# A change to a kernel

A Trainium2 kernel in Tile. Each change is traced through the code before it is run; then its result is given, and at the end why.

## The inputs

From the reference program:

~~~python
D_MODEL = 1024
BATCH = 1
SEQ = 256
DEPTH = 1
SB_HEADS = 8
SB_HEAD_DIM = 64
SB_WIDTH = SB_HEADS * SB_HEAD_DIM
SB_BLOCK = 128
GLA_HEADS = 4
GLA_DK = 64
GLA_DV = 128
GLA_KW = GLA_HEADS * GLA_DK
GLA_VW = GLA_HEADS * GLA_DV
GLA_RANK = 16
GLA_TAU = 16.0
GLA_CHUNK = 64
D_FF = 2816
CONV_WIDTH = 3
EPS = 1e-6
IN_SIZES = (SB_WIDTH, SB_WIDTH, SB_WIDTH,
            GLA_KW, GLA_KW, GLA_VW, GLA_VW,
            GLA_RANK,
            D_MODEL, D_MODEL)
IN_TOTAL = sum(IN_SIZES)
D_POOL = D_MODEL // 2
POOL_WINDOWS = (2, 4, 8, 16)
N_POOL_GROUPS = len(POOL_WINDOWS)
POOL_GROUP_DIM = D_POOL // N_POOL_GROUPS
V_HEAD_DIM = 64
N_HEADS = (D_MODEL // 2) // V_HEAD_DIM
D_ATTN = N_HEADS * V_HEAD_DIM
D_MIX = D_POOL + D_ATTN
QK_NOPE_DIM = 64
QK_ROPE_DIM = 32
QK_DIM = QK_NOPE_DIM + QK_ROPE_DIM
Q_LORA_RANK = D_MODEL // 4
KV_LORA_RANK = D_MODEL // 8
ROPE_THETA = 10000.0
Q_BLOCK = 128
D_IN_PROJ = D_POOL + Q_LORA_RANK + KV_LORA_RANK + QK_ROPE_DIM
N_EXPERTS = 32
def setup_inputs(seed=0):
    out = dict(first_inputs(seed))
    for name, value in second_inputs(seed + 1).items():
        if name != "x":
            out[name + "_2"] = value
    return out
def setup_inputs(seed=0):
    import zlib
    import numpy as np
    out = dict(_drawn_inputs(seed))
    spreads = {}
    factors = {'b_gate': 2.955, 'conv_b': 3.005, 'b_gate_up_2': 8.0, 'b_down_2': 8.0, 'b_router_2': 3.091}
    for name, (base, spread) in spreads.items():
        noise = np.random.default_rng([zlib.crc32(name.encode()), seed]).standard_normal(out[name].shape)
        drawn = base * np.exp(spread * noise) if base else spread * noise
        out[name] = __import__('jax').numpy.asarray(drawn.astype(out[name].dtype))
    for name, factor in factors.items():
        out[name] = (out[name] * factor).astype(out[name].dtype)
    return out
~~~

## The kernel

This version passes the check below. Parts that the changes do not touch are left out, as marked.

~~~python
from contextlib import ExitStack
import numpy as np
import concourse.bass as bass
import concourse.tile as tile
from concourse import mybir
F32 = mybir.dt.float32
F32R = mybir.dt.float32r
BF16 = mybir.dt.bfloat16
I32 = mybir.dt.int32
U32 = mybir.dt.uint32
AF = mybir.ActivationFunctionType
OP = mybir.AluOpType
AX = mybir.AxisListType
PSUM = bass.MemoryType.PSUM
PE = mybir.EngineType.PE
P = 128
T = 256
D = 1024
DC = 8
NF = 22
NE = 32
CAP = 64
EPS = 1e-6
NEG = -1.0e30
RING_A = 3
RING_B = 2
RING_C = 6
RING = RING_A + RING_B + RING_C
QSCALE = 96.0 ** -0.5
ALPHA = 1.702
LIMIT = 7.0
VEC = {}
# ... lines 33 to 38 left out
NVEC = _n
CST = {}
# ... lines 41 to 45 left out
NCST = _n
# ... lines 47 to 52 left out
TWO_PI = 6.283185307179586
MAGIC = 12582912.0
PI_LO = 3.1415925
TWO_PI_PARTS = (6.28125, 0.0019350051879882812, 3.0199159795074593e-07)
W_IN_ORDER = (("gqk", 1536), ("gv", 2048), ("sbq", 0), ("sbk", 512), ("sbv", 1024), ("gr", 2560),
# ... lines 58 to 61 left out
    def put(name, v):
        a, b = CST[name]
        c[:, a:b] = v
    put("suf", np.where(i[:, None] >= i[None, :], -1.0, 0.0))
    same = (i[:, None] // 64) == (i[None, :] // 64)
# ... lines 67 to 141 left out
def build(nc, tc, a, out, dump=lambda name, ap: None, upto=99):
    ctx = ExitStack()
    mm = nc.tensor.matmul
    act = nc.scalar.activation
    vtt = nc.vector.tensor_tensor
    vts = nc.vector.tensor_scalar
    stt = nc.vector.scalar_tensor_tensor
    with ctx:
        enter = ctx.enter_context
        enter(tc.manual_schedule(engines={PE, mybir.EngineType.SP}))
        cp = enter(tc.tile_pool(name="cp", bufs=1))
        ring = [enter(tc.tile_pool(name="ra", bufs=RING_A))] * RING_A
        aux = enter(tc.tile_pool(name="aux", bufs=4, space=PSUM))
        front = ExitStack()
        fenter = front.enter_context
        mmp = fenter(tc.tile_pool(name="mm", bufs=4, space=PSUM))
        hl = fenter(tc.tile_pool(name="hl", side="right", bufs=3))
        fc = fenter(tc.tile_pool(name="fc", side="right", bufs=1))
        rs = fenter(tc.tile_pool(name="rs", side="right", bufs=1))
        phase = ExitStack()
        ctx.push(phase)
        def table(name, after=None):
            phase.close()
            with tc.issue_after(after.ins) if after else ExitStack():
                pre = tc.keep_in_program_order(nc.scalar.preload_act_table_set(name))
            phase.enter_context(tc.issue_after(pre.ins if hasattr(pre, "ins") else pre))
        LNEXP = "natural_log_exp_and_others"
        table(LNEXP)
        def load(pool, name, shape, ap, rows=P):
            t = pool.tile(shape, F32, name=name)
            nc.sync.dma_start(out=t if rows == P else t[0:rows, :], in_=ap)
            return t
        def ring_tile():
            ring.append(ring.pop(0))
            return ring[-1].tile([P, 4096], F32, name="w")
        def wload(ap, n=4096):
            t = ring_tile()
            nc.sync.dma_start(out=t[:, :n], in_=ap)
            return t
        def eload(i):
            t = ring_tile()
            cuts = (0, 4096) if i < 6 * NE - 4 else (0, 2048, 4096) if i < 6 * NE - 1 else (0, 2048, 3072, 4096)
            for p, q in zip(cuts, cuts[1:]):
                nc.sync.dma_start(out=t[:, p:q], in_=a["wexp"][i // 6, i % 6, :, p:q])
            return t
        def bank(pool, name):
            return pool.tile([P, 512], F32, name=name)
        xs = ExitStack()
        xp = xs.enter_context(tc.tile_pool(name="xp", side="right", bufs=1))
        xT = xp.tile([P, DC, T], F32, name="xT")
# ... lines 192 to 200 left out
        def vec(name, j=0, n=1):
            s = VEC[name][0]
            return vecs[:, s + j:s + j + n]
        def const(name):
            s, e = CST[name]
            return cst[:, s:e]
        def const2(name):
            s, e = CS2[name]
            return cst2[:, s:e]
        ident = const2("ident")
        ones = cp.tile([P, P], F32, name="ones")
        nc.vector.memset(ones, 1.0)
        nones = fc.tile([P, P], F32, name="nones")
        nc.vector.memset(nones, -1.0)
        def rstd(ps, n, name, y=None):
            u = rs.tile([P, T], F32, name="rs_u")
            l = rs.tile([P, T], F32, name="rs_l")
            if y is None:
                y = rs.tile([P, T], F32, name=name)
# ... lines 220 to 227 left out
        def split(src, n, name="", pool=None):
            shape = [P, n]
            hi = (pool or hl).tile(shape, F32R, name=name + "hi")
            lo = (pool or hl).tile(shape, F32R, name=name + "lo")
            act(hi, src, AF.Copy)
            vtt(lo, src, hi[:].bitcast(F32), op=OP.subtract)
            return hi, lo
        def split3(src, k, n):
            hi = hl.tile([P, 1024], F32R, name="hi")
            lo = hl.tile([P, 1024], F32R, name="lo")
            hv = hi[:].rearrange("p (k n) -> p k n", k=k)
            lv = lo[:].rearrange("p (k n) -> p k n", k=k)
            act(hv, src, AF.Copy)
            vtt(lv, src, hv.bitcast(F32), op=OP.subtract)
            return hv, lv
        def unit_b(ps, hv, lv, xh, xl, nk, start=True, stop=True):
            for k in range(nk):
                mm(ps, hv[:, k, :], xh[:, k, :], start=start and k == 0, stop=False, skip_group_check=True)
                mm(ps, hv[:, k, :], xl[:, k, :], start=False, stop=False, skip_group_check=True)
            for k in range(nk):
                mm(ps, lv[:, k, :], xh[:, k, :], start=False, stop=stop and k == nk - 1, skip_group_check=True)
# ... lines 249 to 279 left out
        def run(gen):
            for _ in gen:
                pass
        def fill(gens, n):
            for _ in range(n):
                while gens:
                    try:
                        next(gens[0])
                        break
                    except StopIteration:
                        gens.pop(0)
        def colsum(sq, nk, ps, start=True, stop=True):
            for k in range(nk):
                mm(ps, ones, sq[:, k, :], start=start and k == 0, stop=stop and k == nk - 1, skip_group_check=True)
        sq = xp.tile([P, DC, T], F32, name="sq")
        xh = xp.tile([P, DC, T], F32R, name="xh")
        xl = xp.tile([P, DC, T], F32R, name="xl")
# ... lines 297 to 304 left out
        ap1 = ats.enter_context(tc.tile_pool(name="ap1", side="right", bufs=1))
        tp = ats.enter_context(tc.tile_pool(name="tp", side="right", bufs=2))
# ... lines 307 to 309 left out
        def s2():
            return ap1.tile([P, 512], F32, name="s2", bufs=3)
        wt = {}
        for j, (name, _) in enumerate(W_IN_ORDER):
            wt[name] = (lambda j=j: wload(a["win"][j].rearrange("p k n -> p (k n)")))
        gqk = ap1.tile([P, 4, T], F32, name="gqk")
        gq, gk = gqk[:, 0:2, :], gqk[:, 2:4, :]
        vv = ap1.tile([P, 4, 512], F32, name="vv")
        gv, sbv = vv[:, 0:2, :], vv[:, 2:4, :]
        qk = ap1.tile([P, 8, T], F32, name="qk")
        sbq, sbk = qk[:, 0:4, :], qk[:, 4:8, :]
        gr = ap1.tile([P, 4, T], F32, name="gr")
        gates = ap1.tile([P, 16, T], F32, name="gates")
        r0 = rs.tile([P, T], F32, name="r0")
        rcol = fc.tile([P, 2], F32, name="rcol")
        r0b = r0[:].unsqueeze(1).to_broadcast([P, 2, T])
        def ev_cols(dst, scale=None):
            def f(j, ps):
                o, i = dst[:, 2 * j:2 * j + 2, :], ps[:].rearrange("p (a t) -> p a t", a=2)
                if scale is None:
                    vtt(o, i, r0b, op=OP.mult)
                else:
                    stt(o, i, scale, r0b, op0=OP.mult, op1=OP.mult)
            return f
        def ev_gqk(j, ps):
            ev_cols((gq, gk)[j], (0.125, None)[j])(0, ps)
        def ev_rows(dst):
            def f(tt, ps):
                act(dst[:, tt, :], ps, AF.Copy, scale=rcol[:, tt:tt + 1])
            return f
        def later(f):
            yield from f()
# ... lines 342 to 349 left out
        wgs = tuple(ap1.tile([P, DC, 16], F32R, name=n) for n in ("wgh", "wgl"))
# ... lines 351 to 354 left out
        gaT = ap1.tile([16, T], F32, name="gaT")
        vtt(gaT, gaps[:16, :T], r0[0:16, :], op=OP.mult)
        rps = bank(aux, "aux")
        for tt in range(2):
# ... lines 359 to 373 left out
        for tt in range(2):
# ... lines 375 to 378 left out
        ls = ap1.tile([P, 2, 256], F32, name="ls")
        act(t1, aps, AF.Abs)
        act(t1, t1, AF.Exp, scale=-1.0)
# ... lines 382 to 390 left out
        cums = ap1.tile([P, 2, 4, 64], F32, name="ls")
# ... lines 392 to 394 left out
        qdki = ap1.tile([P, 4, T], F32, name="qdki")
        qd, ki = qdki[:, 0:2, :], qdki[:, 2:4, :]
        ke = ap1.tile([P, 2, T], F32, name="ke")
        fl = lambda t: (t if isinstance(t, bass.AP) else t[:]).rearrange("p k t -> p (k t)")
        dec = ap1.tile([P, 2, 4], F32, name="dec")
        act(e1, cumf, AF.Exp)
        vtt(fl(qd), fl(gq), e1, op=OP.mult)
        e2 = s2()
        act(e2, cumf, AF.Exp, scale=-1.0)
        vtt(fl(ki), fl(gk), e2, op=OP.mult)
# ... lines 405 to 409 left out
        vtt(fl(ke), fl(gk), e3, op=OP.mult)
        fill(fillers, 2)
        gm = ap1.tile([P, 1, 128], I32, name="gm")
        nc.vector.tensor_copy(gm[:, 0, :], const("glamask"))
        attT = ap1.tile([P, 2, 4, 128], F32, name="attT")
        nc.gpsimd.memset(attT, 0.0)
        kps = bank(aux, "aux")
        for tt in range(2):
# ... lines 418 to 428 left out
        ket = ap1.tile([P, 2, 2, 128], F32, name="ls")
# ... lines 430 to 445 left out
        S = ap1.tile([P, 3, 2, 128], F32, name="S")
# ... lines 447 to 452 left out
        og = [bank(aux, "aux") for _ in range(2)]
# ... lines 454 to 465 left out
        og_s = ap1.tile([P, 2, 2, T], F32, name="gqk")
        gsq = ap1.tile([P, 2, 512], F32, name="attT")
# ... lines 468 to 475 left out
        gl = ap1.tile([P, 2, 512], F32, name="qdki")
# ... lines 477 to 479 left out
        act(gl, gl, AF.Exp, scale=-0.5)
        vtt(gl[:].rearrange("p a b -> p (a b)"), gl[:].rearrange("p a b -> p (a b)"),
            og_s[:].rearrange("p a b t -> p (a b t)"), op=OP.mult)
        bmask = ap1.tile([P, 128], BF16, name="bmask")
        nc.vector.tensor_copy(bmask, const("sbmask"))
        bid = fc.tile([P, 128], BF16, name="bid")
        nc.vector.tensor_copy(bid, ident)
        sh = ap1.tile([P, 4, T], F32R, name="sh")
        sl = ap1.tile([P, 4, T], F32R, name="sl")
        fill(fillers, 5)
        def sb_z(h):
# ... lines 491 to 498 left out
            l = tp.tile([P, 512], F32, name="t1")[:, :384]
            sp = tp.tile([P, 512], F32, name="t2")[:, :384]
# ... lines 501 to 505 left out
        def sb_c(z, sp):
            suf = const("suf")
            mm(z[:, 0:256], suf, sp[:, 0:256], start=False, stop=False, skip_group_check=True)
            mm(z[:, 128:256], nones, sp[:, 256:384], start=False, stop=False, skip_group_check=True)
            mm(z[:, 256:384], suf, sp[:, 256:384], start=False, stop=True, skip_group_check=True)
            w = tp.tile([P, 512], F32, name="t3")[:, :384]
            act(w, z[:, :384], AF.Exp)
            return w
        def sb_o(h, w, ops):
            o = ops[(h % 2) * 64:(h % 2) * 64 + 64, 0:256]
            mm(o, sbv[:, 0, h * 64:(h + 1) * 64], w[:, 0:256], start=True, stop=False, skip_group_check=True)
            mm(o[:, 128:256], sbv[:, 1, h * 64:(h + 1) * 64], w[:, 256:384], start=False, stop=True,
               skip_group_check=True)
        def sb():
            for p in range(4):
                zz = [sb_z(2 * p + i) for i in range(2)]
                yield
                ww = [sb_c(*v) for v in zz]
                yield
                o = bank(mmp, "mm")
                for i in range(2):
                    sb_o(2 * p + i, ww[i], o)
                act(sh[:, p, :], o[:, :T], AF.Copy)
                vtt(sl[:, p, :], o[:, :T], sh[:, p, :].bitcast(F32), op=OP.subtract)
                yield
# ... lines 531 to 535 left out
        for i, _ in enumerate(sb()):
# ... lines 537 to 541 left out
        posi = ap1.tile([P, T], I32, name="posi")
        nc.gpsimd.dma_start(out=posi, in_=a["pos"].to_broadcast([P, T]))
        rope = const("rope")
        cs = fc.tile([P, T], F32, name="cs")
# ... lines 546 to 560 left out
        bg2 = fc.tile([P, 16], F32, name="bg2")
        vts(bg2, vec("b_gate", 0, 16), 0.5, None, op0=OP.mult)
        ghl = xp.tile([P, DC, T], F32R, name="sq")
# ... lines 564 to 576 left out
        yh = ap1.tile([P, DC, T], F32R, name="vv")
        yl = ap1.tile([P, DC, T], F32R, name="qk")
        wv = [w[:].rearrange("p (k n) -> p k n", k=4) for w in wb]
        for c2 in range(4):
# ... lines 581 to 588 left out
            ya = tp.tile([P, 512], F32, name="t1")
            yb = tp.tile([P, 512], F32, name="t2")
# ... lines 591 to 597 left out
        fh = xp.tile([P, DC, T], F32R, name="xh")
        flo = xp.tile([P, DC, T], F32R, name="xl")
        fg = xp.tile([P, DC, T], F32, name="sq")
# ... lines 601 to 603 left out
        def ev_out(t0):
            def f(j, ps):
# ... lines 606 to 610 left out
                q = tp.tile([P, 2, T], F32, name="t3")
# ... lines 612 to 621 left out
        def ffn_split(w, i):
            v = w[:].rearrange("p (k n) -> p k n", k=DC)
            return zip(*[split3(v[:, :, (2 * i + s) * 128:(2 * i + s + 1) * 128], DC, 128) for s in range(2)])
# ... lines 625 to 631 left out
        ring.extend([enter(tc.tile_pool(name="rb", side="left", bufs=RING_B))] * RING_B)
        tp = xs.enter_context(tc.tile_pool(name="fp", side="right", bufs=2))
        table("gelu_apprx_tanh_and_others")
        acc = [bank(aux, "aux") for _ in range(4)]
        apad = [tp.tile([P, T + 2], F32, name="apad%d" % i, bufs=1) for i in range(2)]
# ... lines 637 to 639 left out
        def ffn_pair(j, hv, lv):
# ... lines 641 to 645 left out
            g = tp.tile([P, T], F32, name="ffg")
            vtt(g, ps[:, T:2 * T], rf, op=OP.mult)
            b = tp.tile([P, T], F32, name="ffb")
# ... lines 649 to 653 left out
            hi = tp.tile([P, T], F32R, name="ffh", bufs=4)
            lo = tp.tile([P, T], F32R, name="ffl", bufs=4)
# ... lines 656 to 658 left out
        def ffn_out(k, hv, lv, cs=range(8), first=False, last=False):
            hi, lo = actq[k]
            for c in cs:
                o = acc[c // 2][:, (c % 2) * T:(c % 2 + 1) * T]
                w1 = hv[:, c * 128:(c + 1) * 128]
                w2 = lv[:, c * 128:(c + 1) * 128]
                mm(o, w1, hi, start=first and c % 2 == 0, stop=False, skip_group_check=True)
                mm(o, w1, lo, start=False, stop=False, skip_group_check=True)
                mm(o, w2, hi, start=False, stop=last, skip_group_check=True)
# ... lines 668 to 692 left out
        bX = enter(tc.tile_pool(name="bX", side="left", bufs=1))
        bx = ExitStack()
        b2x = bx.enter_context(tc.tile_pool(name="b2x", side="left", bufs=1))
        X = bX.tile([P, DC, T], F32, name="X")
        vh = b2x.tile([P, DC, T], F32R, name="vh")
        vl = b2x.tile([P, DC, T], F32R, name="vl")
        gfa = fc.tile([P, DC], F32, name="gfa")
# ... lines 700 to 708 left out
        for c2 in range(4):
            q = tp.tile([P, 2, 2, T], F32, name="nsq", bufs=2)
# ... lines 711 to 714 left out
            for i in range(2):
                q_ = tp.tile([P, T], F32, name=("ffh", "ffl")[i], bufs=4)
                vtt(q_, q[:, i, 0, :], q[:, i, 1, :], op=OP.add)
                sums.append(q_)
        y12 = b2x.tile([P, 2, T], F32, name="y12")
        r1, r12 = y12[:, 0, :], y12[:, 1, :]
        r12b = r12.unsqueeze(1).to_broadcast([P, 2, T])
        def norms():
# ... lines 723 to 726 left out
            u12 = tp.tile([P, 2, T], F32, name="u12", bufs=1)
            l12 = tp.tile([P, 2, T], F32, name="l12", bufs=1)
# ... lines 729 to 741 left out
        def ev_qkv(j, ps):
            if j == 0:
                vtt(qkv["qkl"][:, 0:2, :], ps[:].rearrange("p (a t) -> p a t", a=2), r12b, op=OP.mult)
            else:
                vtt(qkv["qkl"][:, 2, :], ps[:, 0:T], r12, op=OP.mult)
                vtt(qkv["kr"], ps[0:64, T:2 * T], r12[0:64, :], op=OP.mult)
# ... lines 748 to 751 left out
        b2 = front.enter_context(tc.tile_pool(name="b2", side="right", bufs=1))
# ... lines 753 to 759 left out
        wexp = [eload(i) for i in range(RING_A + RING_B - 2)]
        qkl = qkv["qkl"] = b2.tile([P, 3, T], F32, name="qkl")
        kr = qkv["kr"] = b2.tile([64, T], F32, name="kr")
        run(head)
        upad = b2.tile([P, 4, T + 16], F32, name="pa")
        nc.gpsimd.memset(upad[:, :, 0:16], 0.0)
        def ev_u(j, ps):
            vtt(upad[:, 2 * j:2 * j + 2, 16:], ps[:].rearrange("p (a t) -> p a t", a=2), r12b, op=OP.mult)
        ufill = [tile_b(w2s[1], DC, vh, vl, ev_u)]
        fill(ufill, 2)
        q2 = b2.tile([P, 3, T], F32, name="diff")
# ... lines 771 to 774 left out
        ra = b2.tile([P, 2, T], F32, name="pt", bufs=2)
        rb = b2.tile([P, 2, T], F32, name="pt", bufs=2)
# ... lines 777 to 779 left out
        act(rb, rb, AF.Exp, scale=-0.5)
# ... lines 781 to 790 left out
        ps = bank(mmp, "mm")
        mm(ps[64:128, 0:T], const("ksel")[0:64, :], kr, start=True, stop=True)
        krd = b2.tile([P, T], F32, name="krd")
        nc.vector.tensor_copy(krd[64:128, :], ps[64:128, 0:T])
        fill(ufill, 9)
        q4 = b2x.tile([P, 8, T], F32, name="vh")
        k4 = b2x.tile([P, 8, T], F32, name="vl")
        for i in range(2):
            nc.vector.tensor_copy(k4[64:128, 4 * i:4 * i + 4, :], krd[64:128, :].unsqueeze(1).to_broadcast([64, 4, T]))
        V = b2.tile([P, 2, 512], F32, name="V")
# ... lines 801 to 818 left out
        for tt in range(2):
# ... lines 820 to 822 left out
        sA = b2.tile([P, 4, T + 16], F32, name="pb")
        sB = b2.tile([P, 4, T + 16], F32, name="pc")
        W = T + 16
# ... lines 826 to 830 left out
        tmp = b2.tile([P, 4, 16], F32, name="ptmp")
        diff = b2.tile([P, 4, T], F32, name="diff")
        yp = b2.tile([P, 4, T], F32, name="pc")
# ... lines 834 to 839 left out
        q3 = b2.tile([P, 4, T], F32, name="pb")
        mh = b2.tile([P, DC, T], F32R, name="wq")
        ml = b2.tile([P, DC, T], F32R, name="ml")
# ... lines 843 to 864 left out
        bmla = b2.tile([P, 128], BF16, name="bmla")
        nc.vector.tensor_copy(bmla, const("mlamask"))
        def mla_s(h):
# ... lines 868 to 872 left out
            mx = b2.tile([P, 2], F32, name="mx", bufs=3)
# ... lines 874 to 876 left out
            pr = b2.tile([P, 384], F32, name="pr", bufs=3)
            sm = b2.tile([P, 2], F32, name="sm", bufs=3)
# ... lines 879 to 884 left out
        def mla_t(pr):
            ps = bank(mmp, "mm")
            for i in range(3):
                nc.tensor.transpose(ps[:, i * 128:(i + 1) * 128], pr[:, i * 128:(i + 1) * 128], ident)
            pt = b2.tile([P, 384], F32, name="pt", bufs=2)
            nc.scalar.copy(pt, ps[:, 0:384])
            return pt
        def mla_o(p, pts):
            ops = bank(mmp, "mm")
            for st_ in range(2):
                for i in range(2):
                    h = 2 * p + i
                    o = ops[i * 64:i * 64 + 64, 128 * st_:256]
                    mm(o, V[:, st_, h * 64:(h + 1) * 64], pts[i][:, 256 * st_:256 + 128 * st_], start=st_ == 0,
                       stop=st_ == 1, skip_group_check=True)
            act(q3[:, p, :], ops[:, 0:T], AF.Square)
            act(mh[:, 4 + p, :], ops[:, 0:T], AF.Copy, scale=vec("out_attn", p))
            stt(ml[:, 4 + p, :], ops[:, 0:T], vec("out_attn", p), mh[:, 4 + p, :].bitcast(F32),
                op0=OP.mult, op1=OP.subtract)
# ... lines 904 to 918 left out
        def out_part(half, ys, first):
            for k in range(4):
                kc = 4 * half + k
                hi, lo = split(wo2[half][:, k * 1024:(k + 1) * 1024], 1024)
                for tt in range(2):
                    s_ = slice(tt * 128, (tt + 1) * 128)
                    for nh in range(2):
                        n_ = slice(nh * 512, (nh + 1) * 512)
                        for part in range(3):
                            mm(ys[tt][nh], (mh, ml, mh)[part][:, kc, s_], (hi, hi, lo)[part][:, n_],
                               start=first and k == 0 and part == 0, stop=k == 3 and part == 2, skip_group_check=True)
                    yield
        def residual():
            for tt in range(2):
                for c in range(DC):
                    mm(yb[tt][c // 4][:, (c % 4) * 128:(c % 4 + 1) * 128], X[:, c, tt * 128:(tt + 1) * 128], ident,
                       start=c % 4 == 0, stop=False, skip_group_check=True)
                yield
        pm_ = pool_mix()
        hd = heads()
        res = residual()
        outp = [out_part(0, yb, False)]
        next(pm_)
        for step, _ in enumerate(hd):
# ... lines 943 to 947 left out
            if prs_done[0] and len(wexp) < RING_A + RING_B + 1:
                bx.close()
                ring[:0] = [enter(tc.tile_pool(name="rc", side="left", bufs=1))]
# ... lines 951 to 955 left out
        x2m = bX.tile([P, 2, D], F32, name="X")
        x2 = x2m
        for tt in range(2):
# ... lines 959 to 962 left out
        for _ in range(3):
            next(op1)
        sta = bank(mmp, "mm")
        for tt in range(2):
# ... lines 967 to 969 left out
        rt_ = b2.tile([P, 2], F32, name="rt_")
        vts(rt_, sta[:, 0:2], 1.0 / 512, EPS, op0=OP.mult, op1=OP.add)
        act(rt_, rt_, AF.Ln)
        act(rt_, rt_, AF.Exp, scale=-0.5)
        for tt in range(2):
# ... lines 975 to 979 left out
        ring[:0] = [enter(tc.tile_pool(name="rd", side="left", bufs=RING_C - 1))] * (RING_C - 1)
        mo = enter(tc.tile_pool(name="mo", side="right", bufs=1))
        rt = ExitStack()
        rp = rt.enter_context(tc.tile_pool(name="rp", side="right", bufs=1))
        pm = rt.enter_context(tc.tile_pool(name="pm", bufs=4, space=PSUM))
# ... lines 985 to 987 left out
        def token_rstd(name, src, junk):
            ss = mo.tile([P, 2, 2], F32, name="ss")
# ... lines 990 to 992 left out
            u = mo.tile([P, 2], F32, name="tr_u")
            l = mo.tile([P, 2], F32, name="tr_l")
            r = mo.tile([P, 2], F32, name=name)
# ... lines 996 to 1004 left out
        hT = rp.tile([P, 2, DC, 128], F32, name="hT")
        lps = bank(pm, "pm")
        for tt in range(2):
# ... lines 1008 to 1014 left out
        for tt in range(2):
# ... lines 1016 to 1018 left out
        for tt in range(2):
            for nh in range(2):
                mm(y[tt][nh], ident, x2m[:, tt, nh * 512:(nh + 1) * 512], start=True, stop=False, skip_group_check=True)
        rm = token_rstd("rm", lambda tt, nh: x2m[:, tt, nh * 512:(nh + 1) * 512],
                        rp.tile([P, 512], F32, name="junk"))
        lg = rp.tile([P, 2, NE], F32, name="lg")
        for tt in range(2):
            stt(lg[:, tt, :], lps[:, tt * NE:(tt + 1) * NE], rm[:, tt:tt + 1], br, op0=OP.mult, op1=OP.add)
        dump("lg", lg)
        mx = rp.tile([P, 2, 8], F32, name="rmx")
        ix = rp.tile([P, 2, 8], U32, name="rix")
        ixf = rp.tile([P, 2, 4], F32, name="rixf")
        g4 = rp.tile([P, 2, 4], F32, name="g4")
        gs = rp.tile([P, 2], F32, name="gs")
        for tt in range(2):
            nc.vector.max(mx[:, tt, :], lg[:, tt, :])
            nc.vector.max_index(ix[:, tt, :], mx[:, tt, :], lg[:, tt, :])
            vts(g4[:, tt, :], mx[:, tt, 0:4], mx[:, tt, 0:1], None, op0=OP.subtract)
            act(g4[:, tt, :], g4[:, tt, :], AF.Exp, accum_out=gs[:, tt:tt + 1])
        nc.vector.reciprocal(gs, gs)
        nc.vector.tensor_copy(ixf, ix[:, :, 0:4])
        vtt(g4, g4, gs[:].unsqueeze(2).to_broadcast([P, 2, 4]), op=OP.mult)
        oh = rp.tile([P, 8, NE], F32, name="roh")
        og = rp.tile([P, 8, NE], F32, name="rog")
        flat8 = lambda t: t[:].rearrange("p a b -> p (a b)").unsqueeze(2).to_broadcast([P, 8, NE])
        vtt(oh, const2("iota32").unsqueeze(1).to_broadcast([P, 8, NE]), flat8(ixf), op=OP.is_equal)
        vtt(og, oh, flat8(g4), op=OP.mult)
        M = rp.tile([P, 2, NE], F32, name="M")
        G = mo.tile([P, 2, NE], F32, name="G")
        nc.vector.tensor_reduce(M, oh[:].rearrange("p (t k) e -> p t e k", t=2), axis=AX.X, op=OP.add)
        nc.vector.tensor_reduce(G, og[:].rearrange("p (t k) e -> p t e k", t=2), axis=AX.X, op=OP.add)
        ps = bank(pm, "pm")
        uex = const2("uex")
# ... lines 1052 to 1056 left out
        pos = mo.tile([P, 2, NE], F32, name="pos1")
        stt(pos[:].rearrange("p a e -> p (a e)"), ps[:, 0:64], 1.0, M[:].rearrange("p a e -> p (a e)"),
            op0=OP.add, op1=OP.mult)
        cf = mo.tile([1, 3, NE], F32, name="cf")
        over = mo.tile([1, 7], F32, name="over")
        word = mo.tile([1, 7], I32, name="word")
        for b in range(3):
            stt(cf[:, b, :], ps[0:1, 64:96], float((b + 1) * CAP), const2("pow2")[0:1, :], op0=OP.is_gt, op1=OP.mult)
        nc.vector.tensor_reduce(over[:, 0:6], cf[:].rearrange("p b (h e) -> p (b h) e", h=2), axis=AX.X, op=OP.add)
        vtt(over[:, 6:7], over[:, 0:1], over[:, 1:2], op=OP.add)
        nc.vector.tensor_copy(word, over)
        rt.close()
        wk = enter(tc.tile_pool(name="wk", side="right", bufs=1))
        pgu = enter(tc.tile_pool(name="pgu", bufs=1, space=PSUM))
        pg = enter(tc.tile_pool(name="pg", bufs=2, space=PSUM))
        iota = const2("iota")
        def onehots(es, scale, name, block=0, t=None):
            if t is None:
                t = wk.tile([P, 2, len(es) * CAP], F32, name=name)
            for i, e in enumerate(es):
                for tt in range(2):
                    nc.gpsimd.tensor_scalar(t[:, tt, i * CAP:(i + 1) * CAP], iota[:, block * CAP:(block + 1) * CAP],
                                            pos[:, tt, e:e + 1], scale(e, tt), op0=OP.is_equal, op1=OP.mult)
            return t
        def rcol(e, tt):
            return rm[:, tt:tt + 1]
        def gcol(e, tt):
            return G[:, tt, e:e + 1]
        def gather(xg, oh, n, part):
            per = 512 // n
            ps = bank(pg, "tr")
            for j in range(per):
                for tt in range(2):
                    c = part * per + j
                    mm(ps[:, j * n:(j + 1) * n], x2m[:, tt, c * 128:(c + 1) * 128], oh[:, tt, :], start=tt == 0,
                       stop=tt == 1)
            cs_ = slice(part * per, (part + 1) * per)
            vtt(xg[:, cs_, :], ps[:].rearrange("p (a b) -> p a b", a=per),
                gf2[:, cs_].unsqueeze(2).to_broadcast([P, per, n]), op=OP.mult)
        def scatter(og, ot):
            ops = bank(pg, "tr")
            for tt in range(2):
                nc.tensor.transpose(ops[:, tt * 128:(tt + 1) * 128], og[:, tt, :], ident)
            nc.scalar.copy(ot, ops[:, 0:T])
        def hidden(e, xg, wg, wu, um):
            gu = [bank(pgu, "g"), bank(pgu, "u")]
            for i, ws in enumerate((wg, wu)):
                for hf in range(2):
                    q = 32 * (2 * i + hf)
                    mm(gu[i][hf * 64:hf * 64 + 64, :], ident[q:q + 32, q + e:q + e + 1].to_broadcast([32, CAP]),
                       bgu[q:q + 32, :], start=True, stop=False, skip_group_check=True)
                for k in range(DC):
                    for hf in range(2):
                        mm(gu[i][hf * 64:hf * 64 + 64, :], xg[:, k, :],
                           ws[k // 4][:, (k % 4) * D + hf * 512:(k % 4) * D + (hf + 1) * 512],
                           start=False, stop=k == DC - 1, skip_group_check=True)
                t = wk.tile([P, 512], F32, name="sg")
                if i == 0:
                    vts(um, gu[0], LIMIT, None, op0=OP.min)
                    act(t, um, AF.Sigmoid, scale=ALPHA)
                    vtt(um, um, t, op=OP.mult)
                else:
                    vts(t, gu[1], LIMIT, -LIMIT, op0=OP.min, op1=OP.max)
                    stt(um, t, 1.0, um, op0=OP.add, op1=OP.mult)
        def turn(um, at=None):
            ps = bank(pg, "tr")
            for j in range(4):
                nc.tensor.transpose(ps[:, j * 128:(j + 1) * 128], um[:, j * 128:(j + 1) * 128], ident)
            if at is None:
                at = wk.tile([P, 4, 2, CAP], F32, name="sg")
            nc.scalar.copy(at[:], ps[:].rearrange("p (a b c) -> p a b c", a=4, b=2))
            return at
        def down(at, wd):
            ps = bank(pg, "tr")
            for k in range(DC):
                for dh in range(2):
                    mm(ps[dh * 64:dh * 64 + 64, :], at[:, k % 4, k // 4, :],
                       wd[k // 4][:, (k % 4) * D + dh * 512:(k % 4) * D + (dh + 1) * 512],
                       start=k == 0, stop=k == DC - 1, skip_group_check=True)
            return ps
        def down_half(at, wdh):
            ps = bank(pg, "tr")
            for k in range(DC):
                r_ = slice((k % 2) * 64, (k % 2) * 64 + 64)
                mm(ps[r_, :], at[:, k % 4, k // 4, :], wdh[:, k * 512:(k + 1) * 512], start=k < 2, stop=k >= DC - 2,
                   skip_group_check=True)
            return ps
        def over_if(e, block):
            w = words[2 * (block - 1) + e // 16]
            return tc.If(((w >> (e % 16)) & 1) > 0, preferred_fallthrough_block=False)
        def over_hidden(e, w, block=1):
            onehots([e], rcol, "", block, oh_x)
            gather(xg_x, oh_x, CAP, 0)
            hidden(e, xg_x, w[0:2], w[2:4], stash[block - 1])
            if block < 3:
                with over_if(e, block + 1):
                    over_hidden(e, w, block + 1)
        def over_down(e, wd, block=1):
            onehots([e, e], gcol, "", block, og_x)
            scatter(og_x, ot_x)
            st_ = stash[block - 1]
            at_ = turn(st_)
            for dh, ps in enumerate(down_half(at_, w) for w in wd) if e == NE - 1 else ((None, down(at_, wd)),):
                nc.scalar.copy(st_, ps)
                for tt in range(2):
                    for d_ in range(2) if dh is None else (dh,):
                        r_ = slice(d_ * 64, d_ * 64 + 64) if dh is None else slice(0, 128)
                        mm(y[tt][d_], ot_x[r_, tt * 128:(tt + 1) * 128], st_[r_, :], start=False, stop=False,
                           skip_group_check=True)
            if block < 3:
                with over_if(e, block + 1):
                    over_down(e, wd, block + 1)
        def pair_onehots(e):
            return onehots([e, e + 1], rcol, "oh"), onehots([e, e + 1], gcol, "og")
        def combine(ot, ds, tt, rows=slice(0, 128), halves=(0, 1)):
            for dh in halves:
                mm(y[tt][dh], ot[rows, tt * 128:(tt + 1) * 128], ds[rows, dh * 512:(dh + 1) * 512], start=False,
                   stop=False, skip_group_check=True)
        def xg_tile():
            return wk.tile([P, DC, 2 * CAP], F32, name="xg")
        def ot_tile():
            return wk.tile([P, T], F32, name="ot", bufs=2)
        bdn = load(wk, "ds", [P, D], a["bdn"], rows=NE)
        gt = ot_tile()
        oh, og = pair_onehots(0)
        xg = xg_tile()
        for part in range(2):
            gather(xg, oh, 2 * CAP, part)
        ot = ot_tile()
        scatter(og, ot)
        ps = bank(pg, "tr")
        for tt in range(2):
            nc.tensor.transpose(ps[0:NE, tt * 128:(tt + 1) * 128], G[:, tt, :], ident)
        nc.scalar.copy(gt[0:NE, :], ps[0:NE, 0:T])
        pend = None
        for e in range(NE):
            while len(wexp) < 6 * e + 6:
                wexp.append(eload(len(wexp)))
            wg, wu, wd = (wexp[6 * e + 2 * i:6 * e + 2 * i + 2] for i in range(3))
            odd = e % 2
            um = wk.tile([P, 512], F32, name="um")
            if e == NE - 1:
                for nh in range(2):
                    ps = bank(pg, "tr")
                    mm(ps, ones[0:1, :], gfin[0:1, nh * 512:(nh + 1) * 512], start=True, stop=True)
                    nc.scalar.copy(gfin[:, nh * 512:(nh + 1) * 512], ps)
            hidden(e, xg[:, :, odd * CAP:(odd + 1) * CAP], wg, wu, um)
            if e == 0:
                for tt in range(2):
                    for nh in range(2):
                        mm(y[tt][nh], gt[0:NE, tt * 128:(tt + 1) * 128], bdn[0:NE, nh * 512:(nh + 1) * 512], start=False, stop=False,
                           skip_group_check=True)
            while len(wexp) < min(6 * e + 4 + RING, 6 * NE):
                wexp.append(eload(len(wexp)))
            if e == 0:
                at = turn(um)
            elif not odd:
                combine(*pend, 0)
                at = turn(um)
                combine(*pend, 1)
            elif e + 1 < NE:
                oh, og = pair_onehots(e + 1)
                xg = xg_tile()
                gather(xg, oh, 2 * CAP, 0)
                at = turn(um)
                gather(xg, oh, 2 * CAP, 1)
                ot_next = ot_tile()
                scatter(og, ot_next)
            else:
                combine(ot, ds, 0, slice(0, 64))
                at = turn(um, wk.tile([P, 4, 2, 2 * CAP], F32, name="xg")[:, :, :, 0:CAP])
                combine(ot, ds, 1, slice(0, 64))
                ot_last = ot_tile()
                scatter(onehots([e, e], gcol, "og"), ot_last)
            if not odd:
                ds = wk.tile([P, D], F32, name="ds")
            if e < NE - 1:
                ps = down(at, wd)
                for dh in range(2):
                    nc.scalar.copy(ds[odd * 64:odd * 64 + 64, dh * 512:(dh + 1) * 512], ps[dh * 64:dh * 64 + 64, :])
            if e == NE - 2:
                spare = ring_tile()
                stash = [spare[:, i * 512:(i + 1) * 512] for i in range(4)]
                gfin = spare[:, 2048:3072]
                xg_x = spare[:, 3072:3584].rearrange("p (k n) -> p k n", k=DC)
                oh_x = spare[:, 3584:3712].rearrange("p (a n) -> p a n", a=2)
                og_x = spare[:, 3712:3968].rearrange("p (a n) -> p a n", a=2)
                ot_x = stash[3][:, 0:T]
                nc.sync.dma_start(out=gfin[0:1, :], in_=a["gfin"])
                _, any_ = nc.values_load_multi_w_load_instructions(word[:, 6:7], min_val=0, max_val=131070)
                with tc.If(any_[0] > 0, preferred_fallthrough_block=False):
                    _, words = nc.values_load_multi_w_load_instructions(word[:, 0:6], min_val=0, max_val=65535)
                    nc.gpsimd.memset(spare[:, 0:2048], 0.0)
                    wx = [ring_tile() for _ in range(4)]
                    for x in range(NE):
                        with over_if(x, 1):
                            for i in range(4):
                                nc.sync.dma_start(out=wx[i], in_=a["wexp"][x, i])
                            over_hidden(x, wx)
                            for i in range(2):
                                nc.sync.dma_start(out=wx[i], in_=a["wexp"][x, 4 + i])
                            over_down(x, wx[0:2])
            while len(wexp) < min(6 * e + 6 + RING, 6 * NE):
                wexp.append(eload(len(wexp)))
            if odd and e + 1 < NE:
                pend = (ot, ds)
                ot = ot_next
        ds = wk.tile([P, D], F32, name="ds")
        ss = mo.tile([P, 2, 2], F32, name="ss")
        junk = wk.tile([P, 512], F32, name="sg")
        res = [stash[0:2], stash[2:4]]
        table(LNEXP, nc.scalar.copy(ds[:, 0:512], down_half(at, wd[0])))
        ps = down_half(at, wd[1])
        nc.scalar.copy(ds[:, 512:768], ps[:, 0:256])
        nc.vector.tensor_copy(ds[:, 768:1024], ps[:, 256:512])
        for tt in range(2):
            combine(ot_last, ds, tt, halves=(0,))
            act(junk, y[tt][0], AF.Square, accum_out=ss[:, tt, 0:1])
            vtt(res[tt][0], y[tt][0], gfin[:, 0:512], op=OP.mult)
        for tt in range(2):
            combine(ot_last, ds, tt, halves=(1,))
        u, b, r, l = (mo.tile([P, 2], F32, name=n) for n in ("fin_u", "fin_b", "fin_r", "fin_l"))
        vts(b, ss[:, :, 0], 1.0 / D, EPS, op0=OP.mult, op1=OP.add)
        for tt in range(2):
            c = slice(tt, tt + 1)
            act(junk, y[tt][1], AF.Square, accum_out=ss[:, tt, 1:2])
            act(l[:, c], ss[:, tt, 1:2], AF.Ln, scale=1.0 / D, bias=b[:, c])
            act(r[:, c], l[:, c], AF.Exp, scale=-0.5)
            stt(u[:, c], ss[:, tt, 1:2], 1.0 / D, b[:, c], op0=OP.mult, op1=OP.add)
            stt(u[:, c], r[:, c], u[:, c], r[:, c], op0=OP.mult, op1=OP.mult)
# ... lines 1287 to 1289 left out
        for tt in range(2):
            act(res[tt][0], res[tt][0], AF.Copy, scale=rf[tt])
            stt(res[tt][1], y[tt][1], rf[tt], gfin[:, 512:1024], op0=OP.mult, op1=OP.mult)
            for nh in range(2):
                nc.sync.dma_start(out=out[0, tt * 128:(tt + 1) * 128, nh * 512:(nh + 1) * 512], in_=res[tt][nh])
def kernel(**inputs):
    import concourse.bacc as _bacc
    from concourse.bass_utils import run_bass_kernel_spmd as _run
    nc = _bacc.Bacc("TRN2", target_bir_lowering=False, num_devices=1)
    arrays = layout(inputs)
    a = {k: nc.dram_tensor("in_" + k, v.shape, mybir.dt.from_np(v.dtype), kind="ExternalInput").ap()
         for k, v in arrays.items()}
    out = nc.dram_tensor("out_0", (1, T, D), F32, kind="ExternalOutput").ap()
    with tile.TileContext(nc) as tc:
        build(nc, tc, a, out)
    r = _run(nc, [{"in_" + k: v for k, v in arrays.items()}], core_ids=[0])
    return r.results[0]["out_0"]
~~~

## The check

Each version is built for the chip and then run in the instruction-level simulator with its race detector on. The run must end, and the outputs must be finite and agree with the reference within bounds. A version can fail by a data race, a semaphore race, a deadlock, NaN or inf, wrong values, a read of memory that it has not written, or a refusal by the build. The simulator fills memory that was never written with NaN and refuses most reads of bytes that still belong to an earlier tile. Tile gives a tile its slot at its first write; tiles of one tag take their slots in the order in which the code first writes them, while other ready work may be reordered; a deadlock over slots is found when the kernel is built.

## Change 1, to the kernel above

~~~diff
--- before.py
+++ after.py
@@ -26,6 +26,7 @@
 RING_B = 2
 RING_C = 6
 RING = RING_A + RING_B + RING_C
+EARLY = 2
 QSCALE = 96.0 ** -0.5
 ALPHA = 1.702
 LIMIT = 7.0
@@ -1057,22 +1058,23 @@
         pos = mo.tile([P, 2, NE], F32, name="pos1")
         stt(pos[:].rearrange("p a e -> p (a e)"), ps[:, 0:64], 1.0, M[:].rearrange("p a e -> p (a e)"),
             op0=OP.add, op1=OP.mult)
-        cf = mo.tile([1, 3, NE], F32, name="cf")
-        over = mo.tile([1, 7], F32, name="over")
-        word = mo.tile([1, 7], I32, name="word")
+        cf = rp.tile([1, 3, NE], F32, name="cf")
+        over = rp.tile([1, 8], F32, name="over")
+        word = mo.tile([1, 8], I32, name="word")
         for b in range(3):
             stt(cf[:, b, :], ps[0:1, 64:96], float((b + 1) * CAP), const2("pow2")[0:1, :], op0=OP.is_gt, op1=OP.mult)
         nc.vector.tensor_reduce(over[:, 0:6], cf[:].rearrange("p b (h e) -> p (b h) e", h=2), axis=AX.X, op=OP.add)
-        vtt(over[:, 6:7], over[:, 0:1], over[:, 1:2], op=OP.add)
+        nc.vector.tensor_reduce(over[:, 6:7], cf[:, 0, 0:EARLY], axis=AX.X, op=OP.add)
+        nc.vector.tensor_reduce(over[:, 7:8], over[:, 2:4], axis=AX.X, op=OP.add)
+        vtt(over[:, 6:7], over[:, 6:7], over[:, 7:8], op=OP.add)
         nc.vector.tensor_copy(word, over)
         rt.close()
         wk = enter(tc.tile_pool(name="wk", side="right", bufs=1))
         pgu = enter(tc.tile_pool(name="pgu", bufs=1, space=PSUM))
         pg = enter(tc.tile_pool(name="pg", bufs=2, space=PSUM))
         iota = const2("iota")
-        def onehots(es, scale, name, block=0, t=None):
-            if t is None:
-                t = wk.tile([P, 2, len(es) * CAP], F32, name=name)
+        def onehots(es, scale, name, block=0):
+            t = wk.tile([P, 2, len(es) * CAP], F32, name=name)
             for i, e in enumerate(es):
                 for tt in range(2):
                     nc.gpsimd.tensor_scalar(t[:, tt, i * CAP:(i + 1) * CAP], iota[:, block * CAP:(block + 1) * CAP],
@@ -1144,30 +1146,30 @@
         def over_if(e, block):
             w = words[2 * (block - 1) + e // 16]
             return tc.If(((w >> (e % 16)) & 1) > 0, preferred_fallthrough_block=False)
-        def over_hidden(e, w, block=1):
-            onehots([e], rcol, "", block, oh_x)
-            gather(xg_x, oh_x, CAP, 0)
-            hidden(e, xg_x, w[0:2], w[2:4], stash[block - 1])
-            if block < 3:
-                with over_if(e, block + 1):
-                    over_hidden(e, w, block + 1)
-        def over_down(e, wd, block=1):
-            onehots([e, e], gcol, "", block, og_x)
-            scatter(og_x, ot_x)
-            st_ = stash[block - 1]
-            at_ = turn(st_)
+        def over_hidden(e, wg, wu, um, xg_, block=1):
+            oh_ = onehots([e], rcol, "oh", block)
+            gather(xg_, oh_, CAP, 0)
+            hidden(e, xg_, wg, wu, um)
+        def over_down(e, wd, um, ot_, block=1):
+            scatter(onehots([e, e], gcol, "oh", block), ot_)
+            at_ = turn(um)
             for dh, ps in enumerate(down_half(at_, w) for w in wd) if e == NE - 1 else ((None, down(at_, wd)),):
-                nc.scalar.copy(st_, ps)
+                nc.scalar.copy(um, ps)
                 for tt in range(2):
                     for d_ in range(2) if dh is None else (dh,):
                         r_ = slice(d_ * 64, d_ * 64 + 64) if dh is None else slice(0, 128)
-                        mm(y[tt][d_], ot_x[r_, tt * 128:(tt + 1) * 128], st_[r_, :], start=False, stop=False,
+                        mm(y[tt][d_], ot_[r_, tt * 128:(tt + 1) * 128], um[r_, :], start=False, stop=False,
                            skip_group_check=True)
-            if block < 3:
-                with over_if(e, block + 1):
-                    over_down(e, wd, block + 1)
-        def pair_onehots(e):
-            return onehots([e, e + 1], rcol, "oh"), onehots([e, e + 1], gcol, "og")
+        def over_rest(e, wx, um, xgx, block):
+            with over_if(e, block):
+                for i in range(4):
+                    nc.sync.dma_start(out=wx[i], in_=a["wexp"][e, i])
+                over_hidden(e, wx[0:2], wx[2:4], um, xgx, block)
+                for i in range(2):
+                    nc.sync.dma_start(out=wx[i], in_=a["wexp"][e, 4 + i])
+                over_down(e, wx[0:2], um, wk.tile([P, T], F32, name="um"), block)
+                if block < 3:
+                    over_rest(e, wx, um, xgx, block + 1)
         def combine(ot, ds, tt, rows=slice(0, 128), halves=(0, 1)):
             for dh in halves:
                 mm(y[tt][dh], ot[rows, tt * 128:(tt + 1) * 128], ds[rows, dh * 512:(dh + 1) * 512], start=False,
@@ -1176,14 +1178,16 @@
             return wk.tile([P, DC, 2 * CAP], F32, name="xg")
         def ot_tile():
             return wk.tile([P, T], F32, name="ot", bufs=2)
+        stash = wk.tile([P, 512], F32, name="stash")
+        nc.gpsimd.memset(stash, 0.0)
         bdn = load(wk, "ds", [P, D], a["bdn"], rows=NE)
         gt = ot_tile()
-        oh, og = pair_onehots(0)
+        oh = onehots([0, 1], rcol, "oh")
         xg = xg_tile()
         for part in range(2):
             gather(xg, oh, 2 * CAP, part)
         ot = ot_tile()
-        scatter(og, ot)
+        scatter(onehots([0, 1], gcol, "oh"), ot)
         ps = bank(pg, "tr")
         for tt in range(2):
             nc.tensor.transpose(ps[0:NE, tt * 128:(tt + 1) * 128], G[:, tt, :], ident)
@@ -1206,56 +1210,64 @@
                     for nh in range(2):
                         mm(y[tt][nh], gt[0:NE, tt * 128:(tt + 1) * 128], bdn[0:NE, nh * 512:(nh + 1) * 512], start=False, stop=False,
                            skip_group_check=True)
-            while len(wexp) < min(6 * e + 4 + RING, 6 * NE):
-                wexp.append(eload(len(wexp)))
+                first_words = nc.values_load_multi_w_load_instructions(word[:, 0:2], min_val=0, max_val=65535)[1]
+            words = first_words
+            if odd and e >= EARLY:
+                with over_if(e, 1):
+                    over_hidden(e, wg, wu, stash, wk.tile([P, DC, CAP], F32, name="xg"))
+                    if e == NE - 1:
+                        over_down(e, wd, stash, ot_tile())
+            if odd:
+                while len(wexp) < min(6 * e + 4 + RING, 6 * NE):
+                    wexp.append(eload(len(wexp)))
             if e == 0:
                 at = turn(um)
             elif not odd:
                 combine(*pend, 0)
-                at = turn(um)
+                if e < EARLY:
+                    at = turn(um)
                 combine(*pend, 1)
+                if e >= EARLY:
+                    with over_if(e, 1):
+                        over_hidden(e, wg, wu, stash, wk.tile([P, DC, CAP], F32, name="ds"))
+                    at = turn(um)
             elif e + 1 < NE:
-                oh, og = pair_onehots(e + 1)
+                oh = onehots([e + 1, e + 2], rcol, "oh")
                 xg = xg_tile()
                 gather(xg, oh, 2 * CAP, 0)
                 at = turn(um)
                 gather(xg, oh, 2 * CAP, 1)
                 ot_next = ot_tile()
-                scatter(og, ot_next)
+                scatter(onehots([e + 1, e + 2], gcol, "oh"), ot_next)
             else:
                 combine(ot, ds, 0, slice(0, 64))
                 at = turn(um, wk.tile([P, 4, 2, 2 * CAP], F32, name="xg")[:, :, :, 0:CAP])
                 combine(ot, ds, 1, slice(0, 64))
                 ot_last = ot_tile()
-                scatter(onehots([e, e], gcol, "og"), ot_last)
+                scatter(onehots([e, e], gcol, "oh"), ot_last)
+            while len(wexp) < min(6 * e + 4 + RING, 6 * NE):
+                wexp.append(eload(len(wexp)))
             if not odd:
                 ds = wk.tile([P, D], F32, name="ds")
             if e < NE - 1:
                 ps = down(at, wd)
                 for dh in range(2):
                     nc.scalar.copy(ds[odd * 64:odd * 64 + 64, dh * 512:(dh + 1) * 512], ps[dh * 64:dh * 64 + 64, :])
+            if EARLY <= e < NE - 1:
+                with over_if(e, 1):
+                    over_down(e, wd, stash, wk.tile([P, T], F32, name="um"))
             if e == NE - 2:
                 spare = ring_tile()
-                stash = [spare[:, i * 512:(i + 1) * 512] for i in range(4)]
+                res = [[spare[:, (2 * tt + nh) * 512:(2 * tt + nh + 1) * 512] for nh in range(2)] for tt in range(2)]
                 gfin = spare[:, 2048:3072]
-                xg_x = spare[:, 3072:3584].rearrange("p (k n) -> p k n", k=DC)
-                oh_x = spare[:, 3584:3712].rearrange("p (a n) -> p a n", a=2)
-                og_x = spare[:, 3712:3968].rearrange("p (a n) -> p a n", a=2)
-                ot_x = stash[3][:, 0:T]
+                xgx = spare[:, 3072:3584].rearrange("p (k n) -> p k n", k=DC)
                 nc.sync.dma_start(out=gfin[0:1, :], in_=a["gfin"])
-                _, any_ = nc.values_load_multi_w_load_instructions(word[:, 6:7], min_val=0, max_val=131070)
-                with tc.If(any_[0] > 0, preferred_fallthrough_block=False):
+                _, rest = nc.values_load_multi_w_load_instructions(word[:, 6:7], min_val=0, max_val=262143)
+                with tc.If(rest[0] > 0, preferred_fallthrough_block=False):
                     _, words = nc.values_load_multi_w_load_instructions(word[:, 0:6], min_val=0, max_val=65535)
-                    nc.gpsimd.memset(spare[:, 0:2048], 0.0)
                     wx = [ring_tile() for _ in range(4)]
                     for x in range(NE):
-                        with over_if(x, 1):
-                            for i in range(4):
-                                nc.sync.dma_start(out=wx[i], in_=a["wexp"][x, i])
-                            over_hidden(x, wx)
-                            for i in range(2):
-                                nc.sync.dma_start(out=wx[i], in_=a["wexp"][x, 4 + i])
-                            over_down(x, wx[0:2])
+                        over_rest(x, wx, stash, xgx, 1 if x < EARLY else 2)
             while len(wexp) < min(6 * e + 6 + RING, 6 * NE):
                 wexp.append(eload(len(wexp)))
             if odd and e + 1 < NE:
@@ -1264,7 +1276,6 @@
         ds = wk.tile([P, D], F32, name="ds")
         ss = mo.tile([P, 2, 2], F32, name="ss")
         junk = wk.tile([P, 512], F32, name="sg")
-        res = [stash[0:2], stash[2:4]]
         table(LNEXP, nc.scalar.copy(ds[:, 0:512], down_half(at, wd[0])))
         ps = down_half(at, wd[1])
         nc.scalar.copy(ds[:, 512:768], ps[:, 0:256])
~~~

### Trace

1. Hunks in order.
 - `EARLY = 2` is new.
 - `cf` and `over` move from `mo` to `rp`. `over` and `word` grow to 8 columns, and columns 6 and 7 get new reduces.
 - `onehots` loses its `t` argument and always takes a `wk` tile. Tag `og` vanishes and tag `oh` serves both kinds.
 - `over_hidden` and `over_down` handle one block each. `over_rest` is a new recursion.
 - A `stash` tile in `wk` is new. The one-hots at the start use `oh` twice.
 - `first_words` is loaded at e=0. New `If` blocks follow `hidden` and `down`, and the ring refill moves.
 - At e=30 `spare` holds `res`, `gfin` and `xgx`, and the rest branch covers block 1 for x<2 and block 2 upward otherwise.

2. Words. The reduce of `cf` writes `over[:, 0:6]`, then `over[:, 6:7]` takes `cf[:, 0, 0:EARLY]`, `over[:, 7:8]` sums columns 2 and 3, and the add goes into column 6. All 8 columns are written before `tensor_copy(word, over)`. If each half's word reaches 65535, as the load bound says, column 6 is at most 131070 plus two small powers, below `max_val=262143`. Block 3 overflow implies block 2 overflow, because the threshold is higher, so columns 4 and 5 need no term. The operands are fp32 SBUF on the Vector engine, and the sums are exact below 2^24, as the Trainium skill states for its fp32 arithmetic.

3. Does `rp` closing lose `cf` or `over`? Their last reader is `tensor_copy(word, over)`, before `rt.close()`, and `word` lives in `mo`. Later reads name only `word`.

4. Space. `wk` loses `og` (2·128·4 = 1024 B) and gains `stash` (2048 B). Outside `wk`, `mo` loses `cf` (384 B) and about 28 B of `over`, while `word` grows by 4 B. Net growth is near 600 B, before padding. The ring takes 11·16384 = 180224 B, X takes 8192 B, and `wk` is now oh 1024 + xg 4096 + ot 2048 + ds 4096 + um 2048 + sg 2048 + stash 2048 = 17408 B. That is 205824 B of about 212992 B. The sizes in `cp` (cst2) are in lines left out, so the total cannot be formed; a small risk stays open.

5. Tag `oh`, one slot. First trip: `onehots([0, 1], rcol, "oh")` is read by both gathers, and only then does the gcol tile get written and read by `scatter`. At odd e=1 the order is rcol one-hots, gather 0, turn, gather 1, gcol one-hots, scatter, so each tile's readers come before the next tile's first write. In PE program order gather 1 precedes the transposes, so no cycle. At e=3 the `If` uses `oh` between the scatter at e=1 and the one-hots for 4 and 5. `over_down` at e=3 comes after `scatter(..., ot_next)`. The variable `oh` is not read past these points.

6. Tag `xg`. At odd e=3 the `If` makes a [P, 8, 64] tile under `xg`. The live `xg` was last read by `hidden(e, xg[:, :, 64:128], ...)` just before. The next `xg_tile()` comes after the `If`. At even e=2 the odd half is still needed, and there the code takes tag `ds` instead: `wk.tile([P, DC, CAP], F32, name="ds")`. Is `ds` free? `combine(*pend, 0)` and `combine(*pend, 1)` are both issued before that `If`, and the new `ds` is made after it. So it is free.

7. Tag `sg`. `hidden` inside the `If` writes two `sg` tiles. At even e the `If` precedes `at = turn(um)`, so `at` is not live. At odd e it also precedes the turn. In `over_down`, `turn` takes `sg` for `at_` after `down(at, wd)` has read `at`. At e=31, `at` goes to `xg`, made after the `If`, and `over_down` there runs before it. This is why turn was moved behind the second combine.

8. Tag `um`. `over_down(..., wk.tile([P, T], F32, name="um"))` follows `turn(um)` of the same e. At e=31 `um` is still unread when the `If` runs, and that call uses `ot_tile()` instead. `ot` has two slots: the pair 30/31 holds one, and pair 28/29's tile was released by the combines at e=30. `ot_last` follows the `If`. No cycle.

9. `stash`. It is memset by GpSimd in SBUF once. `over_hidden` rewrites it whole with `vts(um, gu[0], ...)` and the in-place ops; `over_down` of the same expert reads it under the same bit. Between them at e=2 nothing else writes it. In the rest branch `over_rest` fills and consumes it within one block, and e=30's own `over_down` came earlier. At e=31 `over_hidden` and `over_down` share one `If`, as `EARLY <= e < NE - 1` excludes 31.

10. Ring. Limit 6e+15 lets index 6e+14 be loaded, reusing the slot of 6e+3, the last half of `wu`. At e=2 the refill now follows `over_hidden`, so `wg` and `wu` have had all readers. At e=3 it comes after the odd `If`. The limit 6e+17 comes after `over_down`, freeing `wd`. At e=30 all 192 are requested, `spare` is use 192 and takes the slot of 181, and `wx` takes 182 to 185, halves of `wg`, `wu` and `wd` of expert 30. Their last readers, `hidden`, `down` and the new `If`s, are all before `spare`. SP follows the same order as PE, so no load waits on a later instruction.

11. Is an overflow block lost or counted twice? x=0 and 1: `over_rest(..., 1)` recurses to 2 and 3. x from 2 to 31: block 1 in the loop, 2 and 3 in the rest branch. The branch is entered when column 6 is nonzero, covering exactly those cases. `words = first_words` at each trip restores two-word indexing after e=30 replaced it; block 1 uses only `words[e // 16]`.

12. `over_down` arithmetic. For e=31 the two `down_half` results are copied over `um` one at a time; `at_` is a separate tile, and the generator makes the second product after the first is consumed. Rows 0:128 of `ot_` hold the one-hot twice, summing the even and odd k halves. Other experts use rows 0:64 and 64:128 for the two d halves. `y` accumulates with `start=False`, after the identity matmul that began its banks.

13. PSUM. The tags `tr` (2), `g`, `u` and the four aux banks are as before, eight in all. Each `tr` user in an `If` evacuates before the next needs it. `gather` with n=64 gives per=8, filling 512 columns; each column group finishes its two matmuls before the next `start`, so cleared bits hurt nothing.

14. `spare`: `res` columns 0 to 2047, `gfin` 2048 to 3071, `xgx` 3072 to 3583; no overlap. `gather` writes `xgx` whole before `hidden` reads it. `res` is written by the final multiplies before the output DMAs. The dropped memset served only the old stash.

15. Weighing. No ordering, slot or value fault was followed to an end. The riskiest new access is the even-trip gather into tag `ds`, closed by `combine(*pend, 1)` ahead of the `If`. What remains is SBUF room, which depends on unseen constants, and register pressure from `first_words` held across the loop, on which the Trainium skill does not say. The forecast is a pass.

Verdict before the run: it passes the check (chance of passing: 82 in 100).

### Result

The version passed the check.

## Why change 1 passed

A near version deadlocked:

~~~text
DeadlockException: Deadlock detected!
Tile sg_5796 (needed by I-5733, BassTileConditionalBlock from kernel.py::1230) is waiting for a slot of tag 'sg' (without tag= or offset=, a tile's tag is its name) of pool 'wk' (bufs=1); all of that tag's slots are held by sg_5729.
If the tiles on a line above must be live at the same time, raise bufs= for their tag or give some of them another tag.
  line 1312, in kernel: with tile.TileContext(nc) as tc:
~~~

From that version to this one:

~~~diff
--- before.py
+++ after.py
@@ -1225,9 +1225,11 @@
             elif not odd:
                 combine(*pend, 0)
-                at = turn(um)
+                if e < EARLY:
+                    at = turn(um)
                 combine(*pend, 1)
                 if e >= EARLY:
                     with over_if(e, 1):
                         over_hidden(e, wg, wu, stash, wk.tile([P, DC, CAP], F32, name="ds"))
+                    at = turn(um)
             elif e + 1 < NE:
                 oh = onehots([e + 1, e + 2], rcol, "oh")
~~~

The tightest place is tag `sg`, one slot in `wk`. On even trips from e=2, `over_hidden` inside the `If` calls `hidden`, which makes `t` twice under `name="sg"`. `turn(um)` also puts `at` under `sg`, and `at` is read only by `down(at, wd)`, which stands after the `If`.

In the near version `at = turn(um)` stood between the two combines, ahead of the `If`. The block then needed the slot that `at` still held, while `at`'s reader came later in the PE order that `tc.manual_schedule` fixes. The message says so: the conditional block needs `sg_5796`, and the only slot of tag `sg` is held by `sg_5729`. The message does not name the variable, but `at` is the only `sg` tile written before the `If` and still read after it, and the repair moves only its `turn`, so `sg_5729` is `at`.

This version keeps the early turn only under `if e < EARLY`, where no overflow `If` exists, and otherwise places `at = turn(um)` after the block. The `sg` tiles inside are then finished before `at` is first written.

On odd trips the `If` already precedes the turn. The later `over_down` takes `sg` only after `down` has read `at`. The deciding rule, slots bound at first write and held while the tile is live, with the conditional block waiting as one unit for the slot that a tile inside it needs, comes from the stated check and the message.

On a chip. No chip run of this version is shown, and a pass in the simulator leaves that open.

The trace in hindsight. Step 7 decided it: it names `sg`, sees that `at` must not be live across the even `If`, and cites the moved turn. That is what the near version's deadlock shows. Step 15 instead ranked the gather into tag `ds` as riskiest; the run points at `sg`.

Step 10 is false in "`wx` takes 182 to 185, halves of `wg`, `wu` and `wd`": for expert 30, 182 and 183 are `wu`, 184 and 185 are `wd`; the `wg` half, 181, goes to `spare`. Its conclusion stands.

The result settles step 4's open SBUF total and step 15's doubt about registers. Step 4 rested on left-out lines, and step 2 on an unprinted `pow2`.

To carry over. When a conditional block that makes tiles is put into a loop, check for each single-slot tag used inside whether a tile of that tag made before the block is still read after it; here the `turn` into `sg` was moved behind the `If`.
